# A change to a kernel

A Trainium2 kernel in Tile. Each change is traced through the code before it is run; then its result is given, and at the end why.

## The inputs

From the reference program:

~~~python
D_MODEL = 1024
BATCH = 1
SEQ = 1024
DEPTH = 1
GLA_HEADS = 4
GLA_DK = 128
GLA_DV = 128
GLA_RANK = 16
GLA_TAU = 16.0
GLA_CHUNK = 16
DIL_PATTERNS = ((128, 1), (512, 4), (2048, 16))
DIL_GROUPS = 3
DIL_HEADS = 4
DIL_DH = 128
DIL_BLOCK = 128
N_GROUPS = 4
EXPERTS_PER_GROUP = 8
N_EXPERTS = N_GROUPS * EXPERTS_PER_GROUP
TOP_K = 2
D_EXPERT = 512
MOE_BLOCK = 128
EPS = 1e-6
GLA_QK_W = GLA_HEADS * GLA_DK
GLA_V_W = GLA_HEADS * GLA_DV
DIL_W = DIL_HEADS * DIL_DH
SPLIT_SIZES = (GLA_QK_W, GLA_QK_W, GLA_V_W, GLA_V_W, GLA_RANK) + (DIL_W,) * (3 * DIL_GROUPS)
IN_COLS = sum(SPLIT_SIZES)
SPLIT_POINTS = tuple(int(v) for v in np.cumsum(SPLIT_SIZES)[:-1])
ALIBI_SLOPES = tuple(2.0 ** (-8.0 * (i + 1) / (DIL_GROUPS * DIL_HEADS)) for i in range(DIL_GROUPS * DIL_HEADS))
kernel_name = 'hybrid_gla_dilated_attn_hier_moe'
_drawn_inputs = setup_inputs
def setup_inputs(seed: int = 0) -> dict:
    key = jax.random.key(seed)
    ks = jax.random.split(key, 22)
    def nrm(k, shape, scale):
        return scale * jax.random.normal(k, shape, jnp.float32)
    L = DEPTH
    return {
        'x': nrm(ks[0], (BATCH, SEQ, D_MODEL), 1.0),
        'norm1_g': 1.0 + nrm(ks[1], (L, D_MODEL), 0.02),
        'w_in': nrm(ks[2], (L, D_MODEL, IN_COLS), D_MODEL ** -0.5),
        'w_gla_a2': nrm(ks[3], (L, GLA_RANK, GLA_QK_W), GLA_RANK ** -0.5),
        'b_gla_a': nrm(ks[4], (L, GLA_QK_W), 0.1),
        'gla_out_norm_g': 1.0 + nrm(ks[5], (L, GLA_DV), 0.02),
        'dil_q_norm_g': 1.0 + nrm(ks[6], (L, DIL_GROUPS, DIL_DH), 0.02),
        'dil_k_norm_g': 1.0 + nrm(ks[7], (L, DIL_GROUPS, DIL_DH), 0.02),
        'w_proj_gla': nrm(ks[8], (L, GLA_V_W, D_MODEL), GLA_V_W ** -0.5),
        'w_proj_attn': nrm(ks[9], (L, DIL_W, D_MODEL), DIL_W ** -0.5),
        'w_branch_gate': nrm(ks[10], (L, D_MODEL, 2 * D_MODEL), D_MODEL ** -0.5),
        'b_branch_gate': nrm(ks[11], (L, 2 * D_MODEL), 0.01),
        'w_out': nrm(ks[12], (L, D_MODEL, D_MODEL), D_MODEL ** -0.5),
        'norm2_g': 1.0 + nrm(ks[13], (L, D_MODEL), 0.02),
        'w_router_group': nrm(ks[14], (L, D_MODEL, N_GROUPS), D_MODEL ** -0.5),
        'b_router_group': nrm(ks[15], (L, N_GROUPS), 0.01),
        'w_router_expert': nrm(ks[16], (L, D_MODEL, N_EXPERTS), D_MODEL ** -0.5),
        'b_router_expert': nrm(ks[17], (L, N_EXPERTS), 0.01),
        'w_gate': nrm(ks[18], (L, N_EXPERTS, D_MODEL, D_EXPERT), D_MODEL ** -0.5),
        'w_up': nrm(ks[19], (L, N_EXPERTS, D_MODEL, D_EXPERT), D_MODEL ** -0.5),
        'w_down': nrm(ks[20], (L, N_EXPERTS, D_EXPERT, D_MODEL), D_EXPERT ** -0.5),
    }
def setup_inputs(seed=0):
    import zlib
    import numpy as np
    out = dict(_drawn_inputs(seed))
    spreads = {}
    factors = {'gla_out_norm_g': 3.207,
     'dil_q_norm_g': 5.934,
     'dil_k_norm_g': 8.0,
     'b_branch_gate': 8.0,
     'b_router_group': 63.505,
     'b_router_expert': 4.882,
     'norm2_g': 2.74}
    for name, (base, spread) in spreads.items():
        noise = np.random.default_rng([zlib.crc32(name.encode()), seed]).standard_normal(out[name].shape)
        drawn = base * np.exp(spread * noise) if base else spread * noise
        out[name] = jnp.asarray(drawn.astype(out[name].dtype))
    for name, factor in factors.items():
        out[name] = (out[name] * factor).astype(out[name].dtype)
    return out
~~~

## The kernel

This version passes the check below. Parts that the changes do not touch are left out, as marked.

~~~python
import math
from contextlib import ExitStack
import numpy as np
import concourse.bass as bass
import concourse.tile as tile
from concourse import mybir
F32 = mybir.dt.float32
F32R = mybir.dt.float32r
BF16 = mybir.dt.bfloat16
I32 = mybir.dt.int32
U32 = mybir.dt.uint32
U8 = mybir.dt.uint8
AF = mybir.ActivationFunctionType
OP = mybir.AluOpType
AX = mybir.AxisListType
PSUM = bass.MemoryType.PSUM
S = 1024
D = 1024
KT = 8
H = 4
NT = 8
NE = 32
DE = 512
EPS = 1e-6
SLOPES = [2.0 ** (-8.0 * (i + 1) / 12) for i in range(12)]
DILATION = (1, 4, 16)
NEG = -1.0e30
def _consts():
    r = np.arange(128)
    ident = np.eye(128, dtype=np.float32)
    cum = (r[:, None] <= r[None, :]).astype(np.float32) / 16.0
    mean = np.full((128, 128), 1.0 / 128, np.float32)
    before = (r[:, None] < r[None, :]).astype(np.float32)
    mats = np.concatenate([ident, cum, mean, before, np.ones((128, 128), np.float32)], axis=1)
    bias = np.zeros((3, 128, 4, 256), np.float32)
    for g in range(3):
        if g < 2:
            dist = r[:, None] + 128 - np.arange(256)[None, :]
            ok = (dist >= 0) & (dist <= 128)
        else:
            dist = np.zeros((128, 256), np.int64)
            dist[:, 128:] = (r // 2)[:, None] - (r // 2)[None, :]
            ok = np.zeros((128, 256), bool)
            ok[:, 128:] = ((r % 2)[:, None] == (r % 2)[None, :]) & (dist[:, 128:] >= 0)
        for h in range(4):
            b = -np.float32(SLOPES[4 * g + h]) * (DILATION[g] * dist).astype(np.float32)
            bias[g, :, h, :] = np.where(ok, b, np.float32(NEG))
    slots = np.zeros((NE * S, 2), np.float32)
    slots[:, 0] = S + np.arange(NE * S) % 128
    return {"c_mats": mats, "c_bias": bias, "c_slots": slots}
def _layout(inp):
    a = {k: np.asarray(v)[0] if np.asarray(v).ndim and k != "x" else np.asarray(v) for k, v in inp.items()}
    out = {}
    out["x"] = np.asarray(inp["x"])[0]
    w = a["w_in"].reshape(KT, 128, -1)
    def units(cols, n):
        u = w[:, :, cols].reshape(n, KT // n, 128, -1).transpose(0, 2, 1, 3)
        return u.reshape(n, 128, -1)
# ... lines 59 to 79 left out
    wa = a["w_proj_attn"].reshape(4, 128, 8, 128).transpose(2, 1, 0, 3).reshape(8, 128, 512)
    pair = lambda u, c: np.concatenate([u[c], u[c + 1]], axis=1)
    lst = [pair(wg, c) for c in range(0, 8, 2)]
    for c in range(8):
        lst += [wb[c], wb[8 + c]]
        if c % 2 == 0:
            lst.append(pair(wa, c))
    wo = a["w_out"].reshape(4, 2, 128, 2, 512).transpose(3, 0, 2, 1, 4).reshape(8, 128, 1024)
    out["w_mix"] = np.stack(lst + list(wo))
    out["g1"] = a["norm1_g"][None]
    out["g2"] = a["norm2_g"][None]
# ... lines 91 to 93 left out
    out.update(_consts())
    return {k: np.ascontiguousarray(v) for k, v in out.items()}
class Weights:
    def __init__(self, nc, raw, parts, src):
        self.nc, self.raw, self.parts, self.src = nc, raw, parts, list(src)
        self.ready = []
    def fetch(self, n):
        nc = self.nc
        for _ in range(min(n, len(self.src))):
            src = self.src.pop(0)
            raw = self.raw.tile([128, 1024], F32, name="w_raw")
            nc.sync.dma_start(raw if len(src.shape) == 2 else raw.rearrange("p (k c) -> p k c", k=src.shape[1]), src)
            hi = self.parts.tile([128, 1024], F32R, name="w_hi")
            lo = self.parts.tile([128, 1024], F32R, name="w_lo")
            nc.scalar.copy(hi, raw)
            nc.vector.tensor_tensor(lo, raw, hi[:].bitcast(F32), op=OP.subtract)
            self.ready.append((hi, lo))
    def take(self, n):
        got, self.ready = self.ready[:n], self.ready[n:]
        return got
def kernel_body(tc, out, x, w_in, w_alr, w_a2, gains, b_gate, w_mix, g1, g2, w_r, b_r, w_gate, w_up, w_down,
                c_mats, c_bias, c_slots, dbg=None, upto=9):
    nc = tc.nc
    dbg = dbg or {}
    es = ExitStack()
    consts = es.enter_context(tc.tile_pool(name="consts", bufs=1))
    dram = es.enter_context(tc.tile_pool(name="dram", bufs=1, space=bass.MemoryType.DRAM))
    ps_acc = es.enter_context(tc.tile_pool(name="ps_acc", bufs=3, space=PSUM))
    ps_tp = es.enter_context(tc.tile_pool(name="ps_tp", bufs=2, space=PSUM))
    ps_mm = es.enter_context(tc.tile_pool(name="ps_mm", bufs=3, space=PSUM))
    def acc():
        return ps_acc.tile([128, 512], F32, name="acc")
    def tp():
        return ps_tp.tile([128, 512], F32, name="tp")
    def mm():
        return ps_mm.tile([128, 512], F32, name="mm")
    nc.scalar.preload_act_table_set("natural_log_exp_and_others")
    mats = consts.tile([128, 640], F32, name="mats")
    nc.scalar.dma_start(mats, c_mats)
    ident, cum, mean = mats[:, 0:128], mats[:, 128:256], mats[:, 256:384]
    before, ones = mats[:, 384:512], mats[:, 512:640]
    gcol = consts.tile([128, 7], F32, name="gcol")
    nc.scalar.dma_start(gcol, gains)
    qg = consts.tile([128, 3], F32, name="qg")
    nc.vector.tensor_scalar(qg, gcol[:, 1:4], 128.0 ** -0.5, None, op0=OP.mult)
    eps = consts.tile([128, 1], F32, name="eps")
    nc.vector.memset(eps, EPS)
    bgate = consts.tile([128, 16], F32, name="bgate")
    nc.scalar.dma_start(bgate, b_gate)
    def mm3(ps, a, b, first, last):
        (ah, al), (bh, bl) = a, b
        nc.tensor.matmul(ps, ah, bh, start=first, stop=False)
        nc.tensor.matmul(ps, ah, bl, start=False, stop=False)
        nc.tensor.matmul(ps, al, bh, start=False, stop=last)
    og_dram = dram.tile([128, 4, S], F32, name="og_dram")
    oa_dram = dram.tile([3, 128, NT, 512], F32, name="oa_dram")
    sr_dram = dram.tile([3, 64, 128], F32, name="sr_dram")
    st_dram = dram.tile([3, 8, S], F32, name="st_dram")
    f_dram = dram.tile([3, H, S], F32, name="f_dram")
    yg_dram = dram.tile([KT, 128, S], F32, name="yg_dram")
    h2_dram = dram.tile([S, D], F32, name="h2_dram")
    slots_dram = dram.tile([NE * S, 2], F32, name="slots_dram")
    zt_dram = dram.tile([KT, 128, S], F32, name="zt_dram")
    ph = ExitStack()
    strip = ph.enter_context(tc.tile_pool(name="strip", bufs=2))
    raw = ph.enter_context(tc.tile_pool(name="raw", bufs=3))
    parts = ph.enter_context(tc.tile_pool(name="parts", bufs=5))
    stats = ph.enter_context(tc.tile_pool(name="stats", bufs=1))
    small = ph.enter_context(tc.tile_pool(name="small", bufs=2))
    experts = []
    for e in range(NE):
        for w in (w_gate, w_up):
            v = w[e].rearrange("(p k) c -> p k c", k=KT)
            experts += [v[:, 2 * u:2 * u + 2] for u in range(4)]
        v = w_down[e].rearrange("(p k) c -> p k c", k=4)
        experts += [v[:, k] for k in range(4)]
    W = Weights(nc, raw, parts, [w_in[i] for i in range(52)] + [w_mix[i] for i in range(32)] + experts)
    hT2 = [(strip.tile([128, 4, S], F32R, name="s_hi"), strip.tile([128, 4, S], F32R, name="s_lo")) for _ in range(2)]
    hT = [(hT2[k // 4][0][:, k % 4], hT2[k // 4][1][:, k % 4]) for k in range(KT)]
    a2 = ExitStack()
    kv = a2.enter_context(tc.tile_pool(name="kv", bufs=9))
    work = a2.enter_context(tc.tile_pool(name="work", bufs=2))
    g1b = work.tile([128, D], F32, name="w4k", bufs=5)
    nc.gpsimd.dma_start(g1b, bass.AP(tensor=g1.tensor, offset=g1.offset, ap=[[0, 128], [1, D]]))
    xn = []
    for n in range(NT):
        xt = work.tile([128, D], F32, name="w4k", bufs=5)
        nc.sync.dma_start(xt, x[128 * n:128 * n + 128])
        if n == 1:
            W.fetch(4)
        sq = work.tile([128, D], F32, name="w4k", bufs=5)
        ss = small.tile([128, 1], F32, name="ss")
        nc.scalar.activation(sq, xt, AF.Square, accum_out=ss)
        rs = small.tile([128, 1], F32, name="rs")
# ... lines 188 to 190 left out
        for q in range(2):
            pt = tp()
            for j in range(4):
                k = 4 * q + j
                nc.tensor.transpose(pt[:, 128 * j:128 * j + 128], xt[:, 128 * k:128 * k + 128], ident)
            hi = hT2[q][0][:, :, 128 * n:128 * n + 128]
            pv = pt.rearrange("p (k t) -> p k t", k=4)
            nc.scalar.copy(hi, pv)
            nc.vector.tensor_tensor(hT2[q][1][:, :, 128 * n:128 * n + 128], pv, hi.bitcast(F32), op=OP.subtract)
    def tokens(ap, g, i):
        if g == 0:
            return ap[:, 128 * i:128 * i + 128]
        if g == 1:
            d, b = divmod(i, 2)
            return ap[:, 512 * b + d:512 * b + 512:4]
        return ap[:, i::8]
    def project(g, i, units, act=None):
        act = act or hT
        ps = acc()
        for k in range(KT):
            hi, lo = units[k // 2]
            j = 512 * (k % 2)
            mm3(ps, (tokens(act[k][0], g, i), tokens(act[k][1], g, i)), (hi[:, j:j + 512], lo[:, j:j + 512]), k == 0, k == KT - 1)
        return ps
    def columns(units, hf, act=None):
        act = act or hT
        ps = acc()
        cols = slice(512 * hf, 512 * hf + 512)
        for k, (hi, lo) in enumerate(units):
            mm3(ps, (hi, lo), (act[k][0][:, cols], act[k][1][:, cols]), k == 0, k == len(units) - 1)
        return ps
    def split(hi, lo, src):
        nc.scalar.copy(hi, src)
        nc.vector.tensor_tensor(lo, src, hi.bitcast(F32), op=OP.subtract)
    def cut(unit, j, n):
        return [(unit[0][:, 128 * (j + k):128 * (j + k) + 128], unit[1][:, 128 * (j + k):128 * (j + k) + 128]) for k in range(n)]
    def t2k(shape=(128, 512), dt=F32):
        return work.tile(list(shape), dt, name="t2k", bufs=10)
    def w4k(shape=(128, 1024), dt=F32):
        return work.tile(list(shape), dt, name="w4k", bufs=5)
    def normed(ps, gain, name):
        sq = work.tile([128, 512], F32, name="t2k", bufs=10)
        nc.scalar.activation(sq, ps, AF.Square)
        ss = small.tile([128, 4], F32, name="ss4")
        nc.vector.tensor_reduce(ss, sq.rearrange("p (h e) -> p h e", h=4), axis=AX.X, op=OP.add)
        rs = small.tile([128, 4], F32, name="rs4")
        nc.scalar.activation(rs, ss, AF.Ln, bias=eps, scale=1.0 / 128)
        nc.scalar.activation(rs, rs, AF.Exp, scale=-0.5)
        nn = work.tile([128, 512], F32, name="t2k", bufs=10)
        nc.vector.tensor_tensor(nn.rearrange("p (h e) -> p h e", h=4), ps.rearrange("p (h e) -> p h e", h=4),
                                rs[:, :, None].to_broadcast([128, 4, 128]), op=OP.mult)
        pt = tp()
        for h in range(4):
            nc.tensor.transpose(pt[:, 128 * h:128 * h + 128], nn[:, 128 * h:128 * h + 128], ident)
        res = (kv.tile([128, 512], F32, name=name, bufs=9) if name != "qT" else work.tile([128, 512], F32, name="t2k", bufs=10))
        nc.scalar.activation(res, pt, AF.Copy, scale=gain)
        return res
    def attention(g):
        bias = work.tile([128, 4, 256], F32, name="w4k", bufs=5)
        nc.sync.dma_start(bias, c_bias[g])
        sd = stats.tile([128, NT, 2, 4], F32, name="sd", bufs=2)
        uk = W.take(4)
        W.fetch(4)
        kT = [normed(project(g, i, uk), gcol[:, 4 + g:5 + g], "kT") for i in range(NT)]
        uv = W.take(4)
        W.fetch(4)
        v = []
        for i in range(NT):
            ps = project(g, i, uv)
            vt = kv.tile([128, 512], F32, name="v", bufs=9)
            nc.scalar.copy(vt, ps)
            v.append(vt)
        uq = W.take(4)
        W.fetch(4)
        for i in range(NT):
            qT = normed(project(g, i, uq), qg[:, g:g + 1], "qT")
            first = (g == 0 and i == 0) or (g == 1 and i % 2 == 0) or g == 2
            keys = [i] if first else [i - 1, i]
            n = 128 * len(keys)
            s = work.tile([128, 4, n], F32, name="w4k", bufs=5)
            mx, den = sd[:, i, 0], sd[:, i, 1]
            for hh in range(2):
                ps = mm().rearrange("p (h k) -> p h k", h=2)
                for h2 in range(2):
                    h = 2 * hh + h2
                    for c, j in enumerate(keys):
                        nc.tensor.matmul(ps[:, h2, 128 * c:128 * c + 128], qT[:, 128 * h:128 * h + 128],
                                         kT[j][:, 128 * h:128 * h + 128], start=True, stop=True)
                nc.vector.tensor_tensor(s[:, 2 * hh:2 * hh + 2], ps[:, :, :n], bias[:, 2 * hh:2 * hh + 2, 256 - n:], op=OP.add)
            nc.vector.tensor_reduce(mx, s, axis=AX.X, op=OP.max)
            nm = small.tile([128, 4], F32, name="nm")
# ... lines 282 to 286 left out
            for c, j in enumerate(keys):
# ... lines 288 to 290 left out
                pT = work.tile([128, 512], F32, name="t2k", bufs=10)
# ... lines 292 to 300 left out
            ot = work.tile([128, 512], F32, name="t2k", bufs=10)
            nc.vector.tensor_copy(ot, po)
            nc.sync.dma_start(oa_dram[g, :, i], ot)
        pt = tp()
        nc.tensor.transpose(pt[:64, 0:128], sd.rearrange("p i s h -> p (i s h)"), ident)
        sT = work.tile([64, 128], F32, name="sT", bufs=1)
# ... lines 307 to 310 left out
        else:
            nc.sync.dma_start(sr_dram[g], sT)
            sr = work.tile([8, NT, 128], F32, name="w4k", bufs=5)
            nc.sync.dma_start(sr, sr_dram[g].rearrange("(i c) r -> c i r", i=NT))
            sn = work.tile([8, S], F32, name="w4k", bufs=5)
# ... lines 316 to 318 left out
    wr = raw.tile([128, 1024], F32, name="w_raw")[:, 0:128]
# ... lines 320 to 324 left out
    aT = work.tile([32, S], F32, name="w4k", bufs=5)
    nc.vector.memset(aT, 1.0)
    a2b = work.tile([17, 512], F32, name="t2k", bufs=10)
    nc.sync.dma_start(a2b, w_a2)
    for hf in range(2):
        ps = acc()
        for k in range(KT):
            c = slice(512 * hf, 512 * hf + 512)
            mm3(ps[:16], (wa_h[:, 16 * k:16 * k + 16], wa_l[:, 16 * k:16 * k + 16]), (hT[k][0][:, c], hT[k][1][:, c]),
                k == 0, k == KT - 1)
        nc.vector.tensor_copy(aT[:16, 512 * hf:512 * hf + 512], ps[:16])
    uv = W.take(4)
    W.fetch(4)
    la, v = [], []
    for b in range(NT):
        ps = mm()
        nc.tensor.matmul(ps, tokens(aT[:17], 0, b), a2b, start=True, stop=True)
        t = work.tile([128, 512], F32, name="t2k", bufs=10)
        nc.scalar.activation(t, ps, AF.Abs)
        nc.scalar.activation(t, t, AF.Exp, scale=-1.0)
        nc.scalar.activation(t, t, AF.Ln, bias=1.0)
        lt = kv.tile([128, 512], F32, name="kT", bufs=9)
        nc.vector.scalar_tensor_tensor(lt, ps, 0.0, t, op0=OP.min, op1=OP.subtract)
        la.append(lt)
    for b in range(NT):
        ps = project(0, b, uv)
        vt = kv.tile([128, 512], F32, name="v", bufs=9)
        nc.scalar.copy(vt, ps)
        v.append(vt)
    att = []
    for j in range(3):
        t = consts.tile([128, 128], F32, name=f"att{j}")
        nc.vector.memset(t, 0.0)
        att.append(t)
    for h in range(H):
        uw = W.take(2)
        W.fetch(2 if h < H - 1 else 4)
        qk = []
        for c in range(2):
            t = work.tile([128, S], F32, name="w4k", bufs=5)
            for hf in range(2):
                ps = acc()
                cols = slice(512 * hf, 512 * hf + 512)
                for k in range(KT):
                    j = 256 * (k % 4) + 128 * c
                    hi, lo = uw[k // 4]
                    mm3(ps, (hi[:, j:j + 128], lo[:, j:j + 128]), (hT[k][0][:, cols], hT[k][1][:, cols]), k == 0, k == KT - 1)
                nc.scalar.activation(t[:, cols], ps, AF.Copy, scale=128.0 ** -0.5 if c == 0 else 1.0)
            qk.append(t)
        qT, kT = qk
        og = work.tile([128, S], F32, name="w4k", bufs=5)
        state = None
        for b4 in range(2):
# ... lines 378 to 381 left out
            B = work.tile([128, 512], F32, name="t2k", bufs=10)
            nc.vector.tensor_copy(B, pb)
            qi = work.tile([128, 512], F32, name="t2k", bufs=10)
            nc.scalar.activation(qi, B, AF.Exp)
            dec = small.tile([128, 4], F32, name="dec")
# ... lines 387 to 389 left out
            qt = work.tile([128, 512], F32, name="t2k", bufs=10)
# ... lines 391 to 394 left out
            ke = work.tile([128, 512], F32, name="t2k", bufs=10)
# ... lines 396 to 400 left out
            for j in range(4):
# ... lines 402 to 404 left out
                ek = work.tile([128, 4, 128], F32, name="t2k", bufs=10)
# ... lines 406 to 418 left out
                if b < NT - 1:
                    pk = mm()
                    nc.tensor.transpose(pk[:, 0:128], ke[:, t], ident)
                    kr = work.tile([128, 128], F32, name="kr", bufs=2)
                    nc.scalar.copy(kr, pk[:, 0:128])
                    nc.tensor.matmul(pk[:, 128:256], kr, v[b][:, hd], start=True, stop=True)
                    new = work.tile([128, 128], F32, name="state", bufs=3)
# ... lines 426 to 430 left out
            sq = work.tile([128, 512], F32, name="t2k", bufs=10)
# ... lines 432 to 434 left out
            rs = work.tile([128, 512], F32, name="t2k", bufs=10)
# ... lines 436 to 445 left out
    for h in range(H):
        unit = W.take(1)[0]
        W.fetch(1)
        og = w4k()
        nc.sync.dma_start(og, og_dram[:, h])
        for hf in range(2):
            ps = columns(cut(unit, 0, KT), hf)
            t = t2k()
            nc.scalar.activation(t, ps, AF.Sigmoid)
            nc.vector.tensor_tensor(t, t, ps, op=OP.mult)
            nc.vector.tensor_tensor(t, t, og[:, 512 * hf:512 * hf + 512], op=OP.mult)
            hi = kv.tile([128, 512], F32R, name="kT", bufs=9)
            lo = kv.tile([128, 512], F32R, name="v", bufs=9)
            split(hi[:], lo[:], t)
            ogs.append((hi, lo))
    sd = stats.tile([128, 3, 2, 32], F32, name="sdc")
    for g in range(3):
        for j in range(2):
            nc.sync.dma_start(sd[:, g, j], st_dram[g, 4 * j:4 * j + 4].rearrange("h (c t) -> (h c) t", t=32))
    fac = stats.tile([128, 3, 32], F32, name="fac")
    mx = stats.tile([128, 32], F32, name="mxc")
    tmp = stats.tile([128, 3, 32], F32, name="tmpc")
    nc.vector.tensor_tensor(mx, sd[:, 0, 0], sd[:, 1, 0], op=OP.max)
    nc.vector.tensor_tensor(mx, mx, sd[:, 2, 0], op=OP.max)
    nc.vector.tensor_tensor(fac, sd[:, :, 0], mx[:, None, :].to_broadcast([128, 3, 32]), op=OP.subtract)
    nc.scalar.activation(fac, fac, AF.Exp)
    nc.vector.tensor_tensor(tmp, fac, sd[:, :, 1], op=OP.mult)
# ... lines 473 to 483 left out
        for hf in range(2):
# ... lines 485 to 490 left out
    for h in range(H):
        for hf in range(2):
            o = []
            for g in range(3):
                src = oa_dram[g, :, :, 128 * h:128 * h + 128]
                src = (src[:, 4 * hf:4 * hf + 4], src[:, hf::2], src[:, :, 64 * hf:64 * hf + 64])[g]
                ot, ft = t2k(), t2k()
                nc.sync.dma_start(ot.rearrange("p (i r) -> p i r", i=src.shape[1]), src)
                f = f_dram[g, h:h + 1, 512 * hf:512 * hf + 512]
                nc.sync.dma_start(ft, bass.AP(tensor=f.tensor, offset=f.offset, ap=[[0, 128], [1, 512]]))
                n = (1, 4, 8)[g]
                nc.vector.tensor_tensor(ft.rearrange("p (r i) -> p r i", i=n), ot.rearrange("p (i r) -> p r i", i=n),
                                        ft.rearrange("p (r i) -> p r i", i=n), op=OP.mult)
                o.append(ft)
            nc.vector.tensor_tensor(o[0], o[0], o[1], op=OP.add)
            nc.vector.tensor_tensor(o[0], o[0], o[2], op=OP.add)
            hi = kv.tile([128, 512], F32R, name="kT", bufs=9)
            lo = kv.tile([128, 512], F32R, name="v", bufs=9)
            split(hi[:], lo[:], o[0])
            oas.append((hi, lo))
    for c in range(KT):
        ug, ua = W.take(2)
        W.fetch(2)
        if c % 2 == 0:
            up = W.take(1)[0]
            W.fetch(1)
        yt, zt = w4k(), w4k()
        nc.sync.dma_start(yt, yg_dram[c])
        for hf in range(2):
            cols = slice(512 * hf, 512 * hf + 512)
            sg, sa = t2k(), t2k()
            nc.scalar.activation(sg, columns(cut(ug, 0, KT), hf), AF.Sigmoid, bias=bgate[:, c:c + 1])
            last_sig = nc.scalar.activation(sa, columns(cut(ua, 0, KT), hf), AF.Sigmoid, bias=bgate[:, 8 + c:9 + c])
            ps = acc()
            for h, (hi, lo) in enumerate(cut(up, 4 * (c % 2), H)):
                mm3(ps, (hi, lo), oas[2 * h + hf], h == 0, h == H - 1)
            nc.vector.tensor_tensor(sg, sg, yt[:, cols], op=OP.mult)
            nc.vector.tensor_tensor(sa, sa, ps, op=OP.mult)
            nc.vector.tensor_tensor(zt[:, cols], sg, sa, op=OP.add)
        nc.sync.dma_start(zt_dram[c], zt)
    if "zt" in dbg:
        nc.sync.dma_start(dbg["zt"], zt_dram)
    pre = nc.scalar.preload_act_table_set("natural_log_exp_and_others")
    tc.add_manual_dep(pre.ins, last_sig.ins.name,
                      mybir.DependencyInfo(mybir.DependencyClass.NoSync, mybir.DependencyReason.DATA), reason="table order")
    zT = []
    for q in range(2):
        hi, lo = strip.tile([128, 4, S], F32R, name="s_hi"), strip.tile([128, 4, S], F32R, name="s_lo")
        for j in range(4):
            zr = raw.tile([128, 1024], F32, name="w_raw")
            nc.sync.dma_start(zr, zt_dram[4 * q + j])
            split(hi[:, j], lo[:, j], zr)
            zT.append((hi[:, j], lo[:, j]))
    nc.sync.dma_start(slots_dram, c_slots)
    zero = w4k()
    nc.gpsimd.memset(zero, 0.0)
    nc.gpsimd.dma_start(out[S:S + 128], zero)
    g2b = w4k()
    nc.gpsimd.dma_start(g2b, bass.AP(tensor=g2.tensor, offset=g2.offset, ap=[[0, 128], [1, D]]))
    wr_s = stats.tile([128, KT * 36], F32, name="wr_s")
    nc.gpsimd.dma_start(wr_s, w_r)
    br_s = stats.tile([128, 36], F32, name="br_s")
    nc.gpsimd.dma_start(br_s, bass.AP(tensor=b_r.tensor, offset=b_r.offset, ap=[[0, 128], [1, 36]]))
    i32 = stats.tile([128, NE], F32, name="i32")
    nc.gpsimd.iota(i32, pattern=[[1, NE]], base=0, channel_multiplier=0, allow_small_or_imprecise_dtypes=True)
    tok = stats.tile([128, NT], F32, name="tok")
    nc.gpsimd.iota(tok, pattern=[[128, NT]], base=0, channel_multiplier=1, allow_small_or_imprecise_dtypes=True)
    csum = stats.tile([128, NE], F32, name="csum", bufs=2)
    nc.vector.memset(csum, 0.0)
    x2 = []
    ssq = stats.tile([128, 2, NT], F32, name="ssq")
    def residual(n, hf, units):
        cols = slice(512 * hf, 512 * hf + 512)
        xt = t2k()
        nc.sync.dma_start(xt, x[128 * n:128 * n + 128, cols])
        ps = project(0, n, units, zT)
        t = kv.tile([128, 512], F32, name=("kT", "v")[hf], bufs=9)
        nc.vector.tensor_tensor(t, ps, xt, op=OP.add)
        nc.sync.dma_start(out[128 * n:128 * n + 128, cols], t)
        sq = t2k()
        nc.scalar.activation(sq, t, AF.Square, accum_out=ssq[:, hf, n:n + 1])
        return t
    units = W.take(4)
    W.fetch(4)
    for n in range(NT):
        x2.append(residual(n, 0, units))
    units = W.take(4)
    W.fetch(4)
    scatters = []
    for n in range(NT):
        x2b = residual(n, 1, units)
        rs = small.tile([128, 1], F32, name="rs")
        nc.vector.tensor_tensor(rs, ssq[:, 0, n:n + 1], ssq[:, 1, n:n + 1], op=OP.add)
        nc.scalar.activation(rs, rs, AF.Ln, bias=eps, scale=1.0 / D)
        nc.scalar.activation(rs, rs, AF.Exp, scale=-0.5)
        h2 = w4k()
        for hf, t in enumerate((x2[n], x2b)):
            cols = slice(512 * hf, 512 * hf + 512)
            nc.vector.scalar_tensor_tensor(h2.rearrange("t (k p) -> t p k", k=KT)[:, 64 * hf:64 * hf + 64],
                                           t.rearrange("t (p k) -> t p k", k=KT), rs,
                                           g2b[:, cols].rearrange("t (p k) -> t p k", k=KT), op0=OP.mult, op1=OP.mult)
        nc.sync.dma_start(h2_dram[128 * n:128 * n + 128], h2)
        h2T = w4k()
        for q in range(2):
            pt = tp()
            for j in range(4):
                k = 4 * q + j
                nc.tensor.transpose(pt[:, 128 * j:128 * j + 128], h2[:, 128 * k:128 * k + 128], ident)
            nc.scalar.copy(h2T[:, 512 * q:512 * q + 512], pt)
        pl = mm()
        for k in range(KT):
            nc.tensor.matmul(pl[:, 0:36], h2T[:, 128 * k:128 * k + 128], wr_s[:, 36 * k:36 * k + 36], start=k == 0, stop=k == KT - 1)
        lg = small.tile([128, 40], F32, name="lg")
        nc.vector.memset(lg[:, 4:8], NEG)
        nc.vector.tensor_tensor(lg[:, 0:4], pl[:, 0:4], br_s[:, 0:4], op=OP.add)
        nc.vector.tensor_tensor(lg[:, 8:40], pl[:, 4:36], br_s[:, 4:36], op=OP.add)
        top = small.tile([128, 8], F32, name="top")
        idx = small.tile([128, 8], U32, name="idx")
        nc.vector.max(top, lg[:, 0:8])
        nc.vector.max_index(idx, top, lg[:, 0:8])
        gs = small.tile([128, 1], F32, name="gs")
        nc.vector.tensor_copy(gs, idx[:, 0:1])
        ng = small.tile([128, 1], F32, name="ng")
        nc.vector.tensor_scalar(ng, top[:, 0:1], -1.0, None, op0=OP.mult)
        ge = small.tile([128, 4], F32, name="ge")
        gp = small.tile([128, 1], F32, name="gp")
        nc.scalar.activation(ge, lg[:, 0:4], AF.Exp, bias=ng, accum_out=gp)
        nc.vector.reciprocal(gp, gp)
        pen = small.tile([128, 4], F32, name="pen")
        nc.vector.tensor_scalar(pen, i32[:, 0:4], gs, NEG, op0=OP.not_equal, op1=OP.mult)
        le = small.tile([128, 4, 8], F32, name="le")
        nc.vector.tensor_tensor(le, lg[:, 8:40].rearrange("p (g e) -> p g e", g=4), pen[:, :, None].to_broadcast([128, 4, 8]), op=OP.add)
        lef = le.rearrange("p g e -> p (g e)")
        top2 = small.tile([128, 8], F32, name="top2")
        idx2 = small.tile([128, 8], U32, name="idx2")
        nc.vector.max(top2, lef)
        nc.vector.max_index(idx2, top2, lef)
        ei = small.tile([128, 2], F32, name="ei")
        nc.vector.tensor_copy(ei, idx2[:, 0:2])
        row = small.tile([128, 2, 2], F32, name="row")
        df = small.tile([128, 3], F32, name="df")
# ... lines 632 to 639 left out
        oh = small.tile([128, 2, NE], F32, name="oh")
        for j in range(2):
            nc.vector.tensor_scalar(oh[:, j], i32, ei[:, j:j + 1], None, op0=OP.is_equal)
        cnt = small.tile([128, NE], F32, name="cnt")
        nc.vector.tensor_tensor(cnt, oh[:, 0], oh[:, 1], op=OP.add)
        pr = mm()
# ... lines 646 to 649 left out
        rk = small.tile([128, 2], F32, name="rk")
        nc.vector.tensor_reduce(rk, oh, axis=AX.X, op=OP.add)
        cs = stats.tile([128, NE], F32, name="csum", bufs=2)
        nc.vector.tensor_tensor(cs, csum, cnt, op=OP.add)
        csum = cs
        slot = small.tile([128, 2], I32, name="slot")
        nc.vector.scalar_tensor_tensor(slot, ei, float(S), rk, op0=OP.mult, op1=OP.add)
        for j in range(2):
# ... lines 658 to 661 left out
            scatters.append(i)
    sl = w4k((NE, 128, 2))
    nc.sync.dma_start(sl, slots_dram.rearrange("(e s) c -> e s c", e=NE)[:, 0:128])
    pt = tp()
    nc.tensor.transpose(pt[:, 0:NE], sl[:, :, 0], ident[:NE, :NE])
    nc.tensor.transpose(pt[:, NE:2 * NE], sl[:, :, 1], ident[:NE, :NE])
    sidx = stats.tile([128, NE], I32, name="sidx")
    gidx = stats.tile([128, NE], I32, name="gidx")
    wts = stats.tile([128, NE], F32, name="wts")
    nc.vector.tensor_copy(sidx, pt[:, 0:NE])
    nc.vector.tensor_scalar(gidx, pt[:, 0:NE], float(S - 1), None, op0=OP.min)
    nc.vector.tensor_copy(wts, pt[:, NE:2 * NE])
    if "x2" in dbg:
        nc.sync.dma_start(dbg["h2"], h2_dram)
        nc.sync.dma_start(dbg["slots"], slots_dram)
        nc.sync.dma_start(dbg["sidx"], sidx)
        nc.sync.dma_start(dbg["wts"], wts)
    def gather(gi):
        xg = w4k()
        nc.gpsimd.indirect_dma_start(out=xg[:], out_offset=None, in_=h2_dram[:, :], in_offset=bass.IndirectOffsetOnAxis(ap=gi, axis=0),
                                     bounds_check=S - 1, oob_is_err=True)
        return xg
    def expert(gi, si, wt, more):
        xg = gather(gi)
        xh, xl = w4k(dt=F32R), w4k(dt=F32R)
        for q in range(2):
            pt = tp()
            for j in range(4):
                k = 4 * q + j
                nc.tensor.transpose(pt[:, 128 * j:128 * j + 128], xg[:, 128 * k:128 * k + 128], ident)
            split(xh[:, 512 * q:512 * q + 512], xl[:, 512 * q:512 * q + 512], pt)
        xT = [(xh[:, 128 * k:128 * k + 128], xl[:, 128 * k:128 * k + 128]) for k in range(KT)]
        a = t2k()
        pg = project(0, 0, more(), xT)
        nc.scalar.activation(a, pg, AF.Silu)
        pu = project(0, 0, more(), xT)
        ap = t2k()
        nc.vector.tensor_tensor(ap.rearrange("t (k p) -> t p k", k=4), a.rearrange("t (p k) -> t p k", k=4),
                                pu.rearrange("t (p k) -> t p k", k=4), op=OP.mult)
        pt = tp()
        for k in range(4):
            nc.tensor.transpose(pt[:, 128 * k:128 * k + 128], ap[:, 128 * k:128 * k + 128], ident)
        ah, al = t2k(dt=F32R), t2k(dt=F32R)
        split(ah[:], al[:], pt)
        units = more()
        y = w4k()
        for hf in range(2):
            ps = acc()
            for k in range(4):
                c = slice(128 * k, 128 * k + 128)
                mm3(ps, (ah[:, c], al[:, c]), (units[k][0][:, 512 * hf:512 * hf + 512], units[k][1][:, 512 * hf:512 * hf + 512]),
                    k == 0, k == 3)
            nc.scalar.activation(y[:, 512 * hf:512 * hf + 512], ps, AF.Copy, scale=wt)
        nc.gpsimd.indirect_dma_start(out=out[:, :], out_offset=bass.IndirectOffsetOnAxis(ap=si, axis=0), in_=y[:], in_offset=None,
                                     bounds_check=S + 127, oob_is_err=True, compute_op=OP.add)
    def more():
        got = W.take(4)
        W.fetch(4)
        return got
    for e in range(NE):
        expert(gidx[:, e:e + 1], sidx[:, e:e + 1], wts[:, e:e + 1], more)
    pc = mm()
    nc.tensor.matmul(pc[:, 0:NE], ones, csum, start=True, stop=True)
    ex = small.tile([128, NE], F32, name="ex")
# ... lines 726 to 729 left out
    for st in (1, 2, 4, 8, 16):
        nx = small.tile([128, NE], F32, name="cum_e")
# ... lines 732 to 734 left out
    past = small.tile([128, NE], F32, name="past")
    nc.vector.tensor_scalar(past, cum_e, tok[:, 0:1], None, op0=OP.is_le)
    eb = small.tile([128, 3], F32, name="eb")
# ... lines 738 to 741 left out
    pt = tp()
    for j in range(2):
        nc.tensor.transpose(pt[:1, 128 * j:128 * j + 128], eb[:, j:j + 1], ident)
    lst = stats.tile([1, 33], I32, name="lst")
# ... lines 746 to 748 left out
    with tc.For_i(0, todo, 1) as i:
# ... lines 750 to 752 left out
        sb = small.tile([128, 2], F32, name="sb")
        nc.sync.dma_start(sb, slots_dram[bass.ds(e * S + b * 128 + 128, 128)])
        si = small.tile([128, 1], I32, name="si")
        gi = small.tile([128, 1], I32, name="gi")
        nc.vector.tensor_copy(si, sb[:, 0:1])
        nc.vector.tensor_scalar(gi, sb[:, 0:1], float(S - 1), None, op0=OP.min)
        vs = [w[bass.ds(e, 1)].rearrange("o (p k) c -> p (o k) c", k=KT) for w in (w_gate, w_up)]
        srcs = [v[:, 2 * u:2 * u + 2] for v in vs for u in range(4)]
        v = w_down[bass.ds(e, 1)].rearrange("o (p k) c -> p (o k) c", k=4)
        srcs += [v[:, k] for k in range(4)]
        Wb = Weights(nc, raw, parts, srcs)
        def more_b():
            Wb.fetch(4)
            return Wb.take(4)
        expert(gi[:], si[:], sb[:, 1:2], more_b)
    a2.close()
    ph.close()
    es.close()
OUT = (S + 128, D)
_OUTS = [(OUT, "float32")]
def kernel(**inputs):
# ... lines 774 to 777 left out
    for name, a in _layout(inputs).items():
        arrays[f"in_{name}_dram"] = a
        args[name] = nc.dram_tensor(f"in_{name}_dram", a.shape, mybir.dt.from_np(a.dtype), kind="ExternalInput").ap()
    out = nc.dram_tensor("out_0_dram", OUT, F32, kind="ExternalOutput").ap()
# ... lines 782 to 786 left out
~~~

## The check

Each version is built for the chip and then run in the instruction-level simulator with its race detector on. The run must end, and the outputs must be finite and agree with the reference within bounds. A version can fail by a data race, a semaphore race, a deadlock, NaN or inf, wrong values, a read of memory that it has not written, or a refusal by the build. The simulator fills memory that was never written with NaN and refuses most reads of bytes that still belong to an earlier tile. Tile gives a tile its slot at its first write; tiles of one tag take their slots in the order in which the code first writes them, while other ready work may be reordered; a deadlock over slots is found when the kernel is built.

## Change 1, to the kernel above

~~~diff
--- before.py
+++ after.py
@@ -94,19 +94,19 @@
     out.update(_consts())
     return {k: np.ascontiguousarray(v) for k, v in out.items()}
 class Weights:
-    def __init__(self, nc, raw, parts, src):
-        self.nc, self.raw, self.parts, self.src = nc, raw, parts, list(src)
-        self.ready = []
+    def __init__(self, nc, src, room):
+        self.nc, self.src, self.room = nc, list(src), room
+        self.ready, self.i = [], 0
     def fetch(self, n):
         nc = self.nc
         for _ in range(min(n, len(self.src))):
             src = self.src.pop(0)
-            raw = self.raw.tile([128, 1024], F32, name="w_raw")
+            raw, part = self.room(self.i)
+            self.i += 1
             nc.sync.dma_start(raw if len(src.shape) == 2 else raw.rearrange("p (k c) -> p k c", k=src.shape[1]), src)
-            hi = self.parts.tile([128, 1024], F32R, name="w_hi")
-            lo = self.parts.tile([128, 1024], F32R, name="w_lo")
+            hi, lo = part[:, 0], part[:, 1]
             nc.scalar.copy(hi, raw)
-            nc.vector.tensor_tensor(lo, raw, hi[:].bitcast(F32), op=OP.subtract)
+            nc.vector.tensor_tensor(lo, raw, hi.bitcast(F32), op=OP.subtract)
             self.ready.append((hi, lo))
     def take(self, n):
         got, self.ready = self.ready[:n], self.ready[n:]
@@ -155,11 +155,28 @@
     slots_dram = dram.tile([NE * S, 2], F32, name="slots_dram")
     zt_dram = dram.tile([KT, 128, S], F32, name="zt_dram")
     ph = ExitStack()
-    strip = ph.enter_context(tc.tile_pool(name="strip", bufs=2))
+    strip = ph.enter_context(tc.tile_pool(name="strip", bufs=8))
     raw = ph.enter_context(tc.tile_pool(name="raw", bufs=3))
     parts = ph.enter_context(tc.tile_pool(name="parts", bufs=5))
     stats = ph.enter_context(tc.tile_pool(name="stats", bufs=1))
     small = ph.enter_context(tc.tile_pool(name="small", bufs=2))
+    def strips():
+        two = [(strip.tile([128, 2, S], F32R, name="strip"), strip.tile([128, 2, S], F32R, name="strip")) for _ in range(4)]
+        return two, [(two[k // 2][0][:, k % 2], two[k // 2][1][:, k % 2]) for k in range(KT)]
+    hT2, hT = strips()
+    a2 = ExitStack()
+    kv = a2.enter_context(tc.tile_pool(name="kv", bufs=9))
+    work = a2.enter_context(tc.tile_pool(name="work", bufs=2))
+    def ka4(shape=(128, 1024), dt=F32):
+        return kv.tile(list(shape), dt, name="ka", bufs=5)
+    def kb4(shape=(128, 1024), dt=F32):
+        return kv.tile(list(shape), dt, name="kb", bufs=4)
+    def room(i):
+        m = i - 84
+        r = raw.tile([128, 1024], F32, name="w_raw") if m < 0 or m % 8 in (0, 3, 6) else ka4()
+        p = strip.tile([128, 2, 1024], F32R, name="strip") if m >= 0 and m % 13 % 8 < 5 and m % 13 != 12 else \
+            parts.tile([128, 2, 1024], F32R, name="part")
+        return r, p
     experts = []
     for e in range(NE):
         for w in (w_gate, w_up):
@@ -167,12 +184,7 @@
             experts += [v[:, 2 * u:2 * u + 2] for u in range(4)]
         v = w_down[e].rearrange("(p k) c -> p k c", k=4)
         experts += [v[:, k] for k in range(4)]
-    W = Weights(nc, raw, parts, [w_in[i] for i in range(52)] + [w_mix[i] for i in range(32)] + experts)
-    hT2 = [(strip.tile([128, 4, S], F32R, name="s_hi"), strip.tile([128, 4, S], F32R, name="s_lo")) for _ in range(2)]
-    hT = [(hT2[k // 4][0][:, k % 4], hT2[k // 4][1][:, k % 4]) for k in range(KT)]
-    a2 = ExitStack()
-    kv = a2.enter_context(tc.tile_pool(name="kv", bufs=9))
-    work = a2.enter_context(tc.tile_pool(name="work", bufs=2))
+    W = Weights(nc, [w_in[i] for i in range(52)] + [w_mix[i] for i in range(32)] + experts, room)
     g1b = work.tile([128, D], F32, name="w4k", bufs=5)
     nc.gpsimd.dma_start(g1b, bass.AP(tensor=g1.tensor, offset=g1.offset, ap=[[0, 128], [1, D]]))
     xn = []
@@ -193,10 +205,11 @@
             for j in range(4):
                 k = 4 * q + j
                 nc.tensor.transpose(pt[:, 128 * j:128 * j + 128], xt[:, 128 * k:128 * k + 128], ident)
-            hi = hT2[q][0][:, :, 128 * n:128 * n + 128]
-            pv = pt.rearrange("p (k t) -> p k t", k=4)
-            nc.scalar.copy(hi, pv)
-            nc.vector.tensor_tensor(hT2[q][1][:, :, 128 * n:128 * n + 128], pv, hi.bitcast(F32), op=OP.subtract)
+            for j in range(2):
+                hi, lo = (t[:, :, 128 * n:128 * n + 128] for t in hT2[2 * q + j])
+                pv = pt[:, 256 * j:256 * j + 256].rearrange("p (k t) -> p k t", k=2)
+                nc.scalar.copy(hi, pv)
+                nc.vector.tensor_tensor(lo, pv, hi.bitcast(F32), op=OP.subtract)
     def tokens(ap, g, i):
         if g == 0:
             return ap[:, 128 * i:128 * i + 128]
@@ -228,7 +241,7 @@
         return work.tile(list(shape), dt, name="t2k", bufs=10)
     def w4k(shape=(128, 1024), dt=F32):
         return work.tile(list(shape), dt, name="w4k", bufs=5)
-    def normed(ps, gain, name):
+    def normed(ps, gain, res):
         sq = work.tile([128, 512], F32, name="t2k", bufs=10)
         nc.scalar.activation(sq, ps, AF.Square)
         ss = small.tile([128, 4], F32, name="ss4")
@@ -242,7 +255,6 @@
         pt = tp()
         for h in range(4):
             nc.tensor.transpose(pt[:, 128 * h:128 * h + 128], nn[:, 128 * h:128 * h + 128], ident)
-        res = (kv.tile([128, 512], F32, name=name, bufs=9) if name != "qT" else work.tile([128, 512], F32, name="t2k", bufs=10))
         nc.scalar.activation(res, pt, AF.Copy, scale=gain)
         return res
     def attention(g):
@@ -251,19 +263,24 @@
         sd = stats.tile([128, NT, 2, 4], F32, name="sd", bufs=2)
         uk = W.take(4)
         W.fetch(4)
-        kT = [normed(project(g, i, uk), gcol[:, 4 + g:5 + g], "kT") for i in range(NT)]
+        kT = []
+        for i in range(NT):
+            if i % 2 == 0:
+                t = ka4()
+            kT.append(normed(project(g, i, uk), gcol[:, 4 + g:5 + g], t[:, 512 * (i % 2):512 * (i % 2) + 512]))
         uv = W.take(4)
         W.fetch(4)
         v = []
         for i in range(NT):
             ps = project(g, i, uv)
-            vt = kv.tile([128, 512], F32, name="v", bufs=9)
-            nc.scalar.copy(vt, ps)
-            v.append(vt)
+            if i % 2 == 0:
+                t = kb4()
+            v.append(t[:, 512 * (i % 2):512 * (i % 2) + 512])
+            nc.scalar.copy(v[i], ps)
         uq = W.take(4)
         W.fetch(4)
         for i in range(NT):
-            qT = normed(project(g, i, uq), qg[:, g:g + 1], "qT")
+            qT = normed(project(g, i, uq), qg[:, g:g + 1], t2k())
             first = (g == 0 and i == 0) or (g == 1 and i % 2 == 0) or g == 2
             keys = [i] if first else [i - 1, i]
             n = 128 * len(keys)
@@ -343,14 +360,17 @@
         nc.scalar.activation(t, ps, AF.Abs)
         nc.scalar.activation(t, t, AF.Exp, scale=-1.0)
         nc.scalar.activation(t, t, AF.Ln, bias=1.0)
-        lt = kv.tile([128, 512], F32, name="kT", bufs=9)
+        if b % 2 == 0:
+            l2 = ka4()
+        lt = l2[:, 512 * (b % 2):512 * (b % 2) + 512]
         nc.vector.scalar_tensor_tensor(lt, ps, 0.0, t, op0=OP.min, op1=OP.subtract)
         la.append(lt)
     for b in range(NT):
         ps = project(0, b, uv)
-        vt = kv.tile([128, 512], F32, name="v", bufs=9)
-        nc.scalar.copy(vt, ps)
-        v.append(vt)
+        if b % 2 == 0:
+            v2 = kb4()
+        v.append(v2[:, 512 * (b % 2):512 * (b % 2) + 512])
+        nc.scalar.copy(v[b], ps)
     att = []
     for j in range(3):
         t = consts.tile([128, 128], F32, name=f"att{j}")
@@ -454,9 +474,9 @@
             nc.scalar.activation(t, ps, AF.Sigmoid)
             nc.vector.tensor_tensor(t, t, ps, op=OP.mult)
             nc.vector.tensor_tensor(t, t, og[:, 512 * hf:512 * hf + 512], op=OP.mult)
-            hi = kv.tile([128, 512], F32R, name="kT", bufs=9)
-            lo = kv.tile([128, 512], F32R, name="v", bufs=9)
-            split(hi[:], lo[:], t)
+            pr = (ka4 if hf + h % 2 < 2 else kb4)((128, 2, 512), F32R)
+            hi, lo = pr[:, 0], pr[:, 1]
+            split(hi, lo, t)
             ogs.append((hi, lo))
     sd = stats.tile([128, 3, 2, 32], F32, name="sdc")
     for g in range(3):
@@ -504,9 +524,9 @@
                 o.append(ft)
             nc.vector.tensor_tensor(o[0], o[0], o[1], op=OP.add)
             nc.vector.tensor_tensor(o[0], o[0], o[2], op=OP.add)
-            hi = kv.tile([128, 512], F32R, name="kT", bufs=9)
-            lo = kv.tile([128, 512], F32R, name="v", bufs=9)
-            split(hi[:], lo[:], o[0])
+            pr = (ka4 if hf + h % 2 < 2 else kb4)((128, 2, 512), F32R)
+            hi, lo = pr[:, 0], pr[:, 1]
+            split(hi, lo, o[0])
             oas.append((hi, lo))
     for c in range(KT):
         ug, ua = W.take(2)
@@ -533,14 +553,11 @@
     pre = nc.scalar.preload_act_table_set("natural_log_exp_and_others")
     tc.add_manual_dep(pre.ins, last_sig.ins.name,
                       mybir.DependencyInfo(mybir.DependencyClass.NoSync, mybir.DependencyReason.DATA), reason="table order")
-    zT = []
-    for q in range(2):
-        hi, lo = strip.tile([128, 4, S], F32R, name="s_hi"), strip.tile([128, 4, S], F32R, name="s_lo")
-        for j in range(4):
-            zr = raw.tile([128, 1024], F32, name="w_raw")
-            nc.sync.dma_start(zr, zt_dram[4 * q + j])
-            split(hi[:, j], lo[:, j], zr)
-            zT.append((hi[:, j], lo[:, j]))
+    _, zT = strips()
+    for k in range(KT):
+        zr = raw.tile([128, 1024], F32, name="w_raw")
+        nc.sync.dma_start(zr, zt_dram[k])
+        split(zT[k][0], zT[k][1], zr)
     nc.sync.dma_start(slots_dram, c_slots)
     zero = w4k()
     nc.gpsimd.memset(zero, 0.0)
@@ -564,7 +581,9 @@
         xt = t2k()
         nc.sync.dma_start(xt, x[128 * n:128 * n + 128, cols])
         ps = project(0, n, units, zT)
-        t = kv.tile([128, 512], F32, name=("kT", "v")[hf], bufs=9)
+        if hf == 0:
+            x2.append((ka4 if n < 5 else kb4)())
+        t = x2[n][:, cols]
         nc.vector.tensor_tensor(t, ps, xt, op=OP.add)
         nc.sync.dma_start(out[128 * n:128 * n + 128, cols], t)
         sq = t2k()
@@ -573,19 +592,20 @@
     units = W.take(4)
     W.fetch(4)
     for n in range(NT):
-        x2.append(residual(n, 0, units))
+        residual(n, 0, units)
     units = W.take(4)
     W.fetch(4)
     scatters = []
     for n in range(NT):
-        x2b = residual(n, 1, units)
+        residual(n, 1, units)
         rs = small.tile([128, 1], F32, name="rs")
         nc.vector.tensor_tensor(rs, ssq[:, 0, n:n + 1], ssq[:, 1, n:n + 1], op=OP.add)
         nc.scalar.activation(rs, rs, AF.Ln, bias=eps, scale=1.0 / D)
         nc.scalar.activation(rs, rs, AF.Exp, scale=-0.5)
         h2 = w4k()
-        for hf, t in enumerate((x2[n], x2b)):
+        for hf in range(2):
             cols = slice(512 * hf, 512 * hf + 512)
+            t = x2[n][:, cols]
             nc.vector.scalar_tensor_tensor(h2.rearrange("t (k p) -> t p k", k=KT)[:, 64 * hf:64 * hf + 64],
                                            t.rearrange("t (p k) -> t p k", k=KT), rs,
                                            g2b[:, cols].rearrange("t (p k) -> t p k", k=KT), op0=OP.mult, op1=OP.mult)
@@ -681,16 +701,17 @@
         nc.gpsimd.indirect_dma_start(out=xg[:], out_offset=None, in_=h2_dram[:, :], in_offset=bass.IndirectOffsetOnAxis(ap=gi, axis=0),
                                      bounds_check=S - 1, oob_is_err=True)
         return xg
-    def expert(gi, si, wt, more):
+    def rows(gi):
         xg = gather(gi)
-        xh, xl = w4k(dt=F32R), w4k(dt=F32R)
+        xh, xl = kb4(dt=F32R), kb4(dt=F32R)
         for q in range(2):
             pt = tp()
             for j in range(4):
                 k = 4 * q + j
                 nc.tensor.transpose(pt[:, 128 * j:128 * j + 128], xg[:, 128 * k:128 * k + 128], ident)
             split(xh[:, 512 * q:512 * q + 512], xl[:, 512 * q:512 * q + 512], pt)
-        xT = [(xh[:, 128 * k:128 * k + 128], xl[:, 128 * k:128 * k + 128]) for k in range(KT)]
+        return [(xh[:, 128 * k:128 * k + 128], xl[:, 128 * k:128 * k + 128]) for k in range(KT)]
+    def expert(xT, si, wt, more):
         a = t2k()
         pg = project(0, 0, more(), xT)
         nc.scalar.activation(a, pg, AF.Silu)
@@ -718,8 +739,12 @@
         got = W.take(4)
         W.fetch(4)
         return got
+    nxt = rows(gidx[:, 0:1])
     for e in range(NE):
-        expert(gidx[:, e:e + 1], sidx[:, e:e + 1], wts[:, e:e + 1], more)
+        xT = nxt
+        if e < NE - 1:
+            nxt = rows(gidx[:, e + 1:e + 2])
+        expert(xT, sidx[:, e:e + 1], wts[:, e:e + 1], more)
     pc = mm()
     nc.tensor.matmul(pc[:, 0:NE], ones, csum, start=True, stop=True)
     ex = small.tile([128, NE], F32, name="ex")
@@ -760,11 +785,11 @@
         srcs = [v[:, 2 * u:2 * u + 2] for v in vs for u in range(4)]
         v = w_down[bass.ds(e, 1)].rearrange("o (p k) c -> p (o k) c", k=4)
         srcs += [v[:, k] for k in range(4)]
-        Wb = Weights(nc, raw, parts, srcs)
+        Wb = Weights(nc, srcs, lambda i: room(84 + i))
         def more_b():
             Wb.fetch(4)
             return Wb.take(4)
-        expert(gi[:], si[:], sb[:, 1:2], more_b)
+        expert(rows(gi[:]), si[:], sb[:, 1:2], more_b)
     a2.close()
     ph.close()
     es.close()
~~~

### Trace

1. Hunks in order.
   - `Weights` takes a `room(i)` callback. Each unit gets a raw tile and one `[128, 2, 1024]` part tile whose halves are hi and lo.
   - `strip` goes from `bufs=2` with two tags to `bufs=8` with one tag. `strips()` builds four pairs of `[128, 2, S]`. `ka4` (5 slots) and `kb4` (4 slots) replace tags `kT` and `v` (9 each). `room` maps unit index to pool.
   - `W` is built with `room`; the old `hT2`, `hT`, `kv` and `work` lines move up.
   - The hT write loop splits each PSUM tile into two pairs.
   - `normed` receives its result AP. `attention` puts two kT blocks in each `ka` tile and two v blocks in each `kb` tile.
   - GLA `la` and `v` are packed the same way.
   - `ogs` and `oas` use one `(128, 2, 512)` tile per (h, hf), chosen by `hf + h % 2 < 2`.
   - zT comes from a second `strips()`.
   - `residual` writes x2 halves into one 4 KiB tile, `ka` for n < 5, else `kb`.
   - `rows` is split from `expert`, with xh and xl in `kb`; rows of expert e+1 are made before expert e. The dynamic loop uses `room(84 + i)`.

2. Space per partition. Strip: before 2 tags × 2 × 16 KiB = 64 KiB; after 8 × 8 = 64 KiB. Parts: 5 × 2 × 4 = 40 KiB; after 5 × 8 = 40 KiB. kv: 18 × 2 = 36 KiB; after 5 × 4 + 4 × 4 = 36 KiB. The other SBUF pools keep their sizes and PSUM pools are unaltered. Growth is zero, which closes the question of room.

3. Does the hT split write every byte that is read? For q=0, j=0 the pair is `hT2[0]` and the source is `pt[:, 0:256]`, that is k=0,1; j=1 gives `hT2[1]`, k=2,3. For q=1 the pairs are 2 and 3. `hT[k]` reads `two[k // 2][..][:, k % 2]`, which agrees, and n=0..7 covers all 1024 columns. The ScalarE copy and VectorE subtract read PSUM, which the Trainium skill allows both engines, with one PSUM input each. Closed.

4. Do attention tiles fit? kT needs 4 `ka` tiles of 5: i=0 creates t, i=1 writes its columns 512:1024, i=7 writes the fourth. v needs 4 `kb` of 4. The next group's first v write needs the previous group's `kb` tile to be released; its last readers are that group's attention matmuls, traced earlier and not dependent on the new v. GLA `la` takes 4 `ka`, `v` 4 `kb`, on the same footing. The read-side slices such as `kT[j][:, 128 * h:128 * h + 128]` apply to the 512-wide AP, so shapes match. No cycle appears here.

5. How many slots do `oas` tiles need? The line is `pr = (ka4 if hf + h % 2 < 2 else kb4)((128, 2, 512), F32R)`. By hand:
   - h=0: hf=0 gives 0, ka; hf=1 gives 1, ka.
   - h=1: hf=0 gives 1, ka; hf=1 gives 2, kb.
   - h=2: ka, ka.
   - h=3: hf=0 gives ka; hf=1 gives kb.

   That is six `ka` tiles and two `kb` tiles, while `ka4` has `bufs=5`. The sixth `ka` tile is `oas[6]` (h=3, hf=0).

6. Could an earlier one of those six be released before the sixth is written? The reader of `oas` is `mm3(ps, (hi, lo), oas[2 * h + hf], h == 0, h == H - 1)` in the loop over c. `oas[0]` is read at hf=0 for every c from 0 to 7. `oas[1]` is read at hf=1 for every c, and the same holds for 2, 4 and 5. A tile's release depends on all its accessors, so each of the five waits for the trips at c=7. At c=0, hf=0 the accumulation group runs h=0..3, and its h=3 matmuls read `oas[6]`. Those matmuls precede the c=7 matmuls: the accumulation in one `acc` tile cannot be consumed without them, and three `acc` slots cannot hold the remaining groups. `oas[6]` is written by `split`, whose first write needs a `ka` slot. The slot waits for a release, the release waits for c=7 reads, and those wait for `oas[6]`. This is a closed cycle. Reordering does not open it: no accessor of `oas[0]` at c=7 can finish while the c=0 groups still hold every `acc` slot.

7. Could `oas` tiles find other `ka` slots, or does an earlier user leave some? The pool tag has exactly five, and slots held by `la` or `ogs` only reduce what is available. `kb` has four and just two are used there, but slots are not shared between tags. The finding stands. `ogs` uses the identical expression and so also asks for six `ka`. Its consumer sits in lines 473 to 490, left out, so nothing rests on it; if those lines read all heads in the way `oas` is read, the cycle is met there already.

8. Remaining places. `room`: m=0 takes raw and strip; m=1 takes `ka` and strip; m=5,6,7,12 take parts. In each 13 units 9 go to strip and 4 to parts, and units are released in order. About 8 units are live at most, against 8 strip and 5 part slots, so nothing sticks.

9. Units 84 to 87 are fetched while zT holds all eight strip slots. Their copies wait for the last `residual`, whose own units (80 to 83, m < 0) are in parts. `ka` for m=1 waits for `x2[0]`, released after n=0's h2. x2 takes 5 `ka` and 3 `kb`. None of these releases depends on the waiting weights.

10. Experts: xh and xl of e and e+1 use 4 `kb`, the full count; rows of e+2 are traced after expert e's matmuls, so their wait ends. The gather of e+1 reads `h2_dram`, which the scatter into `out` does not touch. In the dynamic loop each trip uses 2 `kb`. Closed.

11. Weighing. Data placement, shapes and bytes agree in the printed lines. The one fault is the demand for six simultaneously live `ka` tiles in five slots, in the printed `oas` code (and likely earlier in `ogs`), and it holds on every schedule. Slot deadlocks are found when the kernel is built, so no simulated value is reached. The forecast is a deadlock.

Verdict before the run: it deadlocks (chance of passing: 3 in 100).

### Result

The version deadlocked.

~~~text
DeadlockException: Deadlock detected!
Tile lg_8369 (needed by I-8370, InstMemset from kernel.py::624) is waiting for a slot of tag 'lg' (without tag= or offset=, a tile's tag is its name) of pool 'small' (bufs=2); all of that tag's slots are held by lg_8134, lg_8251.
Tile ka_5990 (needed by I-5991, InstTensorCopy from kernel.py::236) is waiting for a slot of tag 'ka' (without tag= or offset=, a tile's tag is its name) of pool 'kv' (bufs=5); all of that tag's slots are held by ka_5777, ka_5809, ka_5848, ka_5919, ka_5951.
Tile part_5955 (needed by I-5957, InstTensorCopy from kernel.py::108) is waiting for a slot of tag 'part' (without tag= or offset=, a tile's tag is its name) of pool 'parts' (bufs=5); all of that tag's slots are held by part_5039, part_5044, part_5742, part_5813, part_5884.
Tile w_raw_6177 (needed by I-6179, InstDMACopy from kernel.py::106) is waiting for a slot of tag 'w_raw' (without tag= or offset=, a tile's tag is its name) of pool 'raw' (bufs=3); all of that tag's slots are held by w_raw_5954, w_raw_6047, w_raw_6112.
Tile acc_6118 (needed by I-6119, InstMatmult from kernel.py::145) is waiting for a slot of tag 'acc' (without tag= or offset=, a tile's tag is its name) of pool 'ps_acc' (bufs=3); all of that tag's slots are held by acc_6053, acc_6083, acc_6097.
If the tiles on a line above must be live at the same time, raise bufs= for their tag or give some of them another tag.
  line 807, in kernel: with tile.TileContext(nc) as tc:
~~~

## Trying a fix

Steps 5 to 7 found it. ka_5990 is the sixth `ka` tile; 5777, 5809, 5848, 5919 and 5951 hold `bufs=5`. The ids interleave with the one part fetched per head, placing it in `ogs`. `oas` and `x2`, plus unit m=1, also demand six. A repair must balance both tags.

~~~diff
--- before.py
+++ after.py
@@ -475,5 +475,5 @@
             nc.vector.tensor_tensor(t, t, ps, op=OP.mult)
             nc.vector.tensor_tensor(t, t, og[:, 512 * hf:512 * hf + 512], op=OP.mult)
-            pr = (ka4 if hf + h % 2 < 2 else kb4)((128, 2, 512), F32R)
+            pr = (ka4 if hf == 0 else kb4)((128, 2, 512), F32R)
             hi, lo = pr[:, 0], pr[:, 1]
             split(hi, lo, t)
@@ -525,5 +525,5 @@
             nc.vector.tensor_tensor(o[0], o[0], o[1], op=OP.add)
             nc.vector.tensor_tensor(o[0], o[0], o[2], op=OP.add)
-            pr = (ka4 if hf + h % 2 < 2 else kb4)((128, 2, 512), F32R)
+            pr = (ka4 if hf == 0 else kb4)((128, 2, 512), F32R)
             hi, lo = pr[:, 0], pr[:, 1]
             split(hi, lo, o[0])
@@ -583,5 +583,5 @@
         ps = project(0, n, units, zT)
         if hf == 0:
-            x2.append((ka4 if n < 5 else kb4)())
+            x2.append((ka4 if n < 4 else kb4)())
         t = x2[n][:, cols]
         nc.vector.tensor_tensor(t, ps, xt, op=OP.add)
~~~

`ogs` and `oas` now take four `ka` and four `kb` each, within five and four. Unit m=1 is likely fetched before `x2`; its `ka` tile stays until zT frees a strip slot. Four `x2` tiles beside it make five, and the other four fill `kb`, released before `rows` needs them. No pool grows. The remaining risk is a miscount of fetches through left-out lines or a later fault; neither shows in the printed code, so a pass is likely. Chance of passing: 84 in 100.

The patched version passed the check.

The run confirms that the six-tile demand was the fault: the patch cures it and gives up nothing of the change. It was not run on a chip. "`x2`, plus unit m=1, also demand six" guessed that left-out lines fetch nothing extra, and no run tested the `x2` hunk alone, so its need is unproven. "A repair must balance both tags" is too strong: by the slot counts, five `ka` and three `kb` also fit for `ogs` and for `oas`.

## Why change 1 failed

Tiles of one tag that must be live together may not exceed its `bufs`; the rule comes from the deadlock message and the code. The message shows the first five `ka` tiles of `ogs` still held while the sixth waits. That their reader needs all eight `ogs` tiles is inferred, since it stands in lines left out. Before the change, each (h, hf) took one tile of tag `kT` and one of tag `v`, eight of nine slots in each, so no choice between tags existed to go wrong.

On a chip. The build stops while the instructions are being ordered, so no program exists and nothing reaches a chip.

The trace in hindsight. Steps 5 and 6 decided it, and their count of six `ka` tiles against five slots is right. Step 6's closing words, "the c=0 groups still hold every `acc` slot", are not right: at c = 0 only the `hf` = 0 sum over heads reads `oas[6]`, and it is such sums of successive c that would fill the three `acc` slots; the cycle stands. The message places the stop earlier, in `ogs`, which step 7 left open because the consumer is not printed.

Step 9's "Units 84 to 87 are fetched while zT holds all eight strip slots" assumes four units ready. `W.fetch(2 if h < H - 1 else 4)` leaves six. If the left-out lines keep that level, 84 and 85 are fetched before the first `residual` loop and 86 to 89 before the second. Then m = 1 likely claims `ka` ahead of `x2[0]`, so that step's closure does not follow. The patched version moved `x2[4]` to `kb`, and the run shown that kept it in `ka` stopped earlier, in `ogs`, so this stays untested. Step 8's "About 8 units are live at most" is a guess.

To carry over. When a change merges tags and picks a tile's tag by an expression over loop indices, tabulate that expression for every trip and compare the number of tiles of each tag that must be live together with its `bufs`.
